# A change to a kernel

A Trainium2 kernel in raw Bass. Each change is traced through the code before it is run; then its result is given, and at the end why.

## The inputs

From the reference program:

~~~python
D_MODEL = 1024
BATCH = 1
SEQ = 512
DEPTH = 2
N_HEADS = 16
N_KV_HEADS = 2
HEAD_DIM = 64
GROUP = N_HEADS // N_KV_HEADS
ROT_DIM = HEAD_DIM // 4
ROPE_THETA = 500000.0
WINDOW = 128
BLOCK = 128
CONV_CH = D_MODEL // 2
CONV_WIDTH = 31
D_FF = -(-(8 * D_MODEL) // (3 * 256)) * 256
EPS = 1e-6
Q_W = N_HEADS * HEAD_DIM
KV_W = N_KV_HEADS * HEAD_DIM
IN_W = Q_W + 2 * KV_W + 2 * CONV_CH + 2 * D_MODEL
SPLITS = tuple(int(s) for s in np.cumsum([Q_W, KV_W, KV_W, CONV_CH, CONV_CH, D_MODEL])[:])
DEPTH_2 = 1
EXPAND = 2
D_MIX = EXPAND * D_MODEL
D_SSD = D_MIX // 2
D_SB = D_MIX - D_SSD
N_SSD_HEADS = D_SSD // HEAD_DIM
N_SB_HEADS = D_SB // HEAD_DIM
SSD_GROUPS = 2
SSD_STATE = 128
CONV_WIDTH_2 = 4
D_CONV = D_SSD + 2 * SSD_GROUPS * SSD_STATE
SSD_CHUNK = 128
SB_BLOCK = 128
D_FF_2 = -(-8 * D_MODEL // (3 * 256)) * 256
N_MOD = 6
IN_SPLITS = [int(s) for s in np.cumsum([D_SSD, D_CONV, N_SSD_HEADS, D_SB, D_SB])]
D_IN_PROJ = IN_SPLITS[-1] + D_SB
def setup_inputs(seed=0):
    out = dict(first_inputs(seed))
    for name, value in second_inputs(seed + 1).items():
        if name != "x":
            out[name + "_2"] = value
    return out
def setup_inputs(seed=0):
    import zlib
    import numpy as np
    out = dict(_drawn_inputs(seed))
    spreads = {}
    factors = {'norm_mix': 4.391,
     'q_norm': 8.0,
     'k_norm': 8.0,
     'sinks': 8.0,
     'conv_b': 2.93,
     'conv_ln_g': 5.027,
     'conv_ln_b': 5.571,
     'norm_ffn': 2.827,
     'b_ada_2': 5.878,
     'norm1_w_2': 8.0,
     'conv_b_2': 64.0,
     'd_skip_2': 200.0,
     'ssd_norm_w_2': 173.07,
     'q_norm_w_2': 80.627,
     'k_norm_w_2': 86.918,
     'norm2_w_2': 22.727}
    for name, (base, spread) in spreads.items():
        noise = np.random.default_rng([zlib.crc32(name.encode()), seed]).standard_normal(out[name].shape)
        drawn = base * np.exp(spread * noise) if base else spread * noise
        out[name] = __import__('jax').numpy.asarray(drawn.astype(out[name].dtype))
    for name, factor in factors.items():
        out[name] = (out[name] * factor).astype(out[name].dtype)
    return out
~~~

## The kernel

This version passes the check below. Parts that the changes do not touch are left out, as marked.

~~~python
import concourse.bass as bass
from concourse import mybir
from contextlib import ExitStack
F32, F32R, BF16, I32 = mybir.dt.float32, mybir.dt.float32r, mybir.dt.bfloat16, mybir.dt.int32
ACT, ALU = mybir.ActivationFunctionType, mybir.AluOpType
AX = mybir.AxisListType
P, T, D = 128, 512, 1024
KT = D // P
BLK = T // P
DEPTH = 2
HD, NH = 64, 16
FT = 22
CT, TAPS = 4, 31
EPS = 1e-6
NEG = -1.0e30
# ... lines 16 to 22 stand in the diff
    at, out = 0, {}
    for name, width in spec:
        out[name] = (at, width)
        at += width
    return out, at
LAYER_PARAMS, LAYER_COLS = columns([("norm_mix", KT), ("norm_ffn", KT), ("qk_gain", 9), ("sink", NH),
                                    ("conv_w", CT * TAPS), ("conv_b", CT), ("ln_g", CT), ("ln_b", CT)])
XT = 12
# ... lines 31 to 36 left out
def build(nc, x_t, stream, ada, params, consts, masks, out_t):
    ctx = ExitStack()
    with ctx:
# ... lines 40 to 47 left out
        hh, hl = sb("hh", [P, KT, T], F32R), sb("hl", [P, KT, T], F32R)
        raw = sb("raw", [P, RR, D])
        wh, wl = sb("wh", [P, RW, D], F32R), sb("wl", [P, RW, D], F32R)
        tmp = sb("tmp", [P, 6, T])
# ... lines 52 to 54 left out
        rstd, root = sb("rstd", [P, T]), sb("root", [P, T])
# ... lines 56 to 59 left out
        eps, q_gain, neg_a = small[:, 0:1], small[:, 1:2], small[:, 2:3]
# ... lines 61 to 84 left out
        with ExitStack() as region:
            xc = sb("xc", [P, XT, T], F32, region)
# ... lines 87 to 90 left out
            with ExitStack() as before_heads:
                bn = sb("bn", [P, 2, BLK, P], F32, before_heads)
                xd = sb("xd", [P, D], F32, before_heads)
                pre = sb("pre", [P, 2, T + 3], F32, before_heads)
                dt_t = sb("dt_t", [P, T], F32, before_heads)
                to_end, whole = sb("to_end", [P, BLK, NH], F32, before_heads), sb("whole", [P, BLK, NH], F32, before_heads)
            sb("under_v2", [P, BLK, D], F32, region)
            acs_t = sb("acs_t", [P, T], F32, region)
            dt_acs = sb("dt_acs", [P, 2, BLK, NH], F32, region)
        with ExitStack() as region:
            sh_ = sb("ssd_h", [P, KT, T], F32R, region)
            sp1 = sb("sp1", [P, 2048], F32, region)
            sl_ = sb("ssd_l", [P, KT, T], F32R, region)
            q2, k2 = sb("q2", [P, KT, T], F32, region), sb("k2", [P, KT, T], F32, region)
            v2 = sb("v2", [P, BLK, D], F32, region)
            ls1 = sb("ls1", [P, 1280], F32, region)
        bank = ctx.enter_context(nc.psum_tensor("bank", [P, 8, T], F32))
# ... lines 108 to 122 left out
        used = stage("used")
# ... lines 124 to 126 left out
        root_ready, rstd_ready = stage("root_ready"), stage("rstd_ready")
        hh_ready, hl_ready = stage("hh_ready"), stage("hl_ready")
        x_new = stage("x_new")
        lin_free = stage("lin_free")
# ... lines 131 to 142 left out
        ada_used, mod_sum, mod_ready, cond_ready = (stage(n) for n in ("ada_used", "mod_sum", "mod_ready", "cond_ready"))
        xn_ready, gained = stage("xn_ready"), stage("gained")
        xc_conv, xc_ready = stage("xc_conv"), stage("xc_ready")
        dt_log, neg_a_ready, dt_ready, dt_turned, dt_acs_ready = (stage(n) for n in ("dt_log", "neg_a_ready", "dt_ready", "dt_turned", "dt_acs_ready"))
        end_ready, end_diff, end_exp = stage("end_ready"), stage("end_diff"), stage("end_exp")
        cb_ready, cb_out, bn_turned, bn_out = (stage(n) for n in ("cb_ready", "cb_out", "bn_turned", "bn_out"))
        xs_turned, xg_ready, xd_ready, state_ready, state_out = (stage(n) for n in ("xs_turned", "xg_ready", "xd_ready", "state_ready", "state_out"))
        run_ready, run_diff, run_exp, diff_exp = (stage(n) for n in ("run_ready", "run_diff", "run_exp", "diff_exp"))
        within_ready, across_ready, y_ready, y_out = (stage(n) for n in ("within_ready", "across_ready", "y_ready", "y_out"))
        y_normed, ssdh_ready, ssdl_ready = (stage(n) for n in ("y_normed", "ssdh_ready", "ssdl_ready"))
        blocks_ready, head_root, head_rstd, qk2_normed, v2_turned, v2_out = (stage(n) for n in ("blocks_ready", "head_root", "head_rstd", "qk2_normed", "v2_turned", "v2_out"))
# ... lines 154 to 164 left out
        ssd_added = stage("ssd_added")
# ... lines 166 to 168 left out
        def par_m(name, j=0, n=1, rows=P):
            at = DEPTH * LAYER_COLS + MIX_PARAMS[name][0] + j
            return par[0:rows, at:at + n]
# ... lines 172 to 174 left out
        ident, ones, swap, halves = cst_of("ident"), cst_of("ones"), cst_of("swap"), cst_of("halves")
# ... lines 176 to 180 left out
        M_Q = [9, 10, 13, 16, 18, 20, 22, 24]
        M_SWAP = [11, 14, 17, 19, 21, 23, 25, 27]
        EARLY_GATES = 3
        CO_FROM = 16 - EARLY_GATES
# ... lines 185 to 209 stand in the diff
        block = ctx.enter_context(nc.Block())
        @block.sync
        def _(sp):
            sp.dma_start(par[:, :], params).then_inc(params_in, 16)
# ... lines 214 to 232 left out
        def _(pool):
            def rest(c, slot, raw_slot):
                pool.wait_ge(hi_ready, c + 1)
                nc.gpsimd.tensor_tensor(wl[:, slot, :], raw[:, raw_slot, :], wh[:, slot, :].bitcast(F32),
                                        ALU.subtract).then_inc(lo_ready, 1)
# ... lines 238 to 249 left out
            def tap(l, j):
                w, acc, product = par_l(l, "conv_w", j), conv[:, 0, :], th[:, 0, 6 + j % 2, :]
# ... lines 252 to 260 left out
                    nc.gpsimd.tensor_scalar(acc, acc, 0.5, par_l(l, "conv_b"), ALU.mult, ALU.add).then_inc(pool_conv, 1)
# ... lines 262 to 277 left out
        def _(act):
            links = [0]
            def link(instruction):
                links[0] += 1
                instruction.then_inc(act_linked, 1)
                act.wait_ge(act_linked, links[0])
            af = nc.scalar.activation
            n_chunks = N_CHUNKS
            def round_chunk(c, wait_used=True):
                if isinstance(c, int) and c >= n_chunks:
                    return
                return round_slot(c, c % RW, c % RR, 16 * (c // RR + 1), wait_used)
# ... lines 290 to 298 left out
            def root_of(item, dst, src, mean):
                act.wait_ge(sq_used, item)
                af(dst, src, ACT.Sqrt, bias=eps[0:src.shape[0], :], scale=mean).then_inc(root_ready, 1)
# ... lines 302 to 310 left out
            for l in range(DEPTH):
# ... lines 312 to 351 left out
                def exps(g):
# ... lines 353 to 358 left out
                    for i in range(4):
                        kv, at = i // 2, n * NH + 2 * (2 * j + i % 2) + i // 2
                        af(prob[:, g % 2, i, lo:], bank[:, b + kv, (i % 2) * 2 * P + lo:(i % 2 + 1) * 2 * P], ACT.Exp,
                           bias=neg_max[:, g % 2, i:i + 1], scale=q_scale[:, at:at + 1], accum_out=den[:, g % 2, i:i + 1])
# ... lines 363 to 409 left out
                for t in range(KT):
                    act.wait_ge(used, c0 + C_WO + t + 1)
# ... lines 412 to 414 left out
                    af(hh[:, t, :], x[:, t, :], ACT.Copy, scale=par_l(l, "norm_ffn", t)).then_inc(hh_ready, 1)
                root_of_sum(2 * l + 2)
                cg, mg, pg = c0 + C_GU, l * M_LAYER + M_GU, l * FT
                with act.Fori(0, FT // 2) as i:
                    for p in range(2):
                        s = (cg + 2 * p) % RW
                        act.wait_ge(lin_free, i * 4 + (mg + 2 * p + 1))
                        af(tmp[:, 2 + p, :], tmp[:, 2 + p, :], ACT.Silu).then_inc(ffn_silu, 1)
                        round_slot(i * 4 + (cg + 2 * p + RW), s, s % RR, i * 32 + 16 * ((cg + 2 * p + RW) // RR + 1))
                        act.wait_ge(ffn_act, i * 2 + (pg + p + 1))
                        af(ah[:, bass.ts(i * 2 + p, T)], tmp[:, 4 + p, :], ACT.Copy).then_inc(ah_ready, 1)
# ... lines 426 to 431 left out
                act.wait_ge(used, c0 + C_DN)
# ... lines 433 to 438 left out
            def rounded_tiles(nu, shift):
                n = nu - N1
                for t in range(KT):
                    act.wait_ge(xn_ready, 8 * n + t + 1)
                    bias = {} if shift is None else {"bias": mod[:, shift + t:shift + t + 1]}
                    af(hh[:, t, :], tmp[:, 2 + t % 4, :], ACT.Copy if shift is None else ACT.Identity, **bias).then_inc(hh_ready, 1)
            link(af(touched[:, :], eps[:, :], ACT.Sqrt))
# ... lines 446 to 448 left out
            round_chunk(CB + RW - 1)
            root_of_sum(N1 + 1)
            act.wait_ge(mod_ready, 2)
            rounded_tiles(N1, 0)
# ... lines 453 to 485 stand in the diff
                    act.wait_ge(v2_turned, t - 1)
                af(v_tmp[t % 2][:, :], bank[:, 6, :], ACT.Copy).then_inc(v2_copied, 1)
                round_chunk(CB + B_V + t + RW)
            def put_v(t):
                act.wait_ge(v2_turned, t + 1)
                af(v2[:, :, t * P:t * P + P], bank[:, 7, :].rearrange("p (a b) -> p a b", a=BLK), ACT.Copy).then_inc(v2_out, 1)
            for t in range(KT):
                for e in range(2):
                    act.wait_ge(run_diff, 2 * t + e + 1)
                    af(within[t % 2][e], within[t % 2][e], ACT.Exp).then_inc(diff_exp, 1)
# ... lines 496 to 498 left out
                for e in range(2):
                    af(across[e], bank[:, e, :], ACT.Exp).then_inc(run_exp, 1)
                if t:
                    if t == 1:
                        act.wait_ge(state_out, 3)
# ... lines 504 to 516 stand in the diff
            def head_root_of(j):
                act.wait_ge(sq_used, SB + S_HEADS + j + 1)
                if j >= 2:
# ... lines 520 to 535 stand in the diff
            for t in range(PAIRS):
                for e in range(2):
                    for p in range(2):
                        act.wait_ge(abs_ready, 4 * t + 2 * e + p + 1)
                        af(log1p[e][:, part_at[p]], log1p[e][:, part_at[p]], ACT.Exp, scale=-1.0).then_inc(log_exp, 1)
                for e in range(2):
                    for p in range(2):
                        act.wait_ge(log_exp, 4 * t + 2 * e + p + 1)
                        af(log1p[e][:, part_at[p]], log1p[e][:, part_at[p]], ACT.Ln, bias=1.0).then_inc(log1p_ready, 1)
                if t:
                    heads_out(t - 1)
                for e in range(2):
                    for p in range(2):
                        if p == 0:
# ... lines 550 to 556 stand in the diff
                        round_chunk(CB + B_WO + m + RW)
            heads_out(PAIRS - 1)
            link(af(touched[:, :], eps[:, :], ACT.Sqrt))
            act.wait_ge(mod_ready, 4)
            for t in range(KT):
                act.wait_ge(x_new, XN + t + 1)
                square(SB + S_NORM2 + t, x[:, t, :])
                af(x_gained[:, t, :], x[:, t, :], ACT.Copy, scale=mod_gain[:, 1, t:t + 1]).then_inc(gained, 1)
# ... lines 565 to 568 left out
            with act.Fori(0, FT // 2) as i:
                for p in range(2):
# ... lines 571 to 573 left out
                    af(tmp[:, 2 + p, :], tmp[:, 2 + p, :], ACT.Silu).then_inc(ffn_silu, 1)
                    round_slot(i * 4 + (cg + 2 * p + 1 + RW), (cg + 2 * p + 1) % RW, (cg + 2 * p + 1) % RR, i * 32 + 16 * ((cg + 2 * p + 1 + RW) // RR + 1))
                    act.wait_ge(ffn_act, i * 2 + (pg + p + 1))
                    af(ah[:, bass.ts(i * 2 + p, T)], tmp[:, 4 + p, :], ACT.Copy).then_inc(ah_ready, 1)
# ... lines 578 to 580 left out
        def _(dve):
            links = [0]
            tt, ts, stt = nc.vector.tensor_tensor, nc.vector.tensor_scalar, nc.vector.scalar_tensor_tensor
            roots = [0]
            def link(instruction):
                links[0] += 1
                instruction.then_inc(dve_linked, 1)
                dve.wait_ge(dve_linked, links[0])
            def invert(dst, src):
                roots[0] += 1
                dve.wait_ge(root_ready, roots[0])
                nc.vector.reciprocal(dst, src).then_inc(rstd_ready, 1)
                dve.wait_ge(rstd_ready, roots[0])
            def add_square(item, t):
# ... lines 595 to 597 left out
                if t == 1:
                    tt(root[:, :], tmp[:, item % 2, :], tmp[:, 1 - item % 2, :], ALU.add).then_inc(sq_used, 2)
# ... lines 600 to 608 left out
            for l in range(DEPTH):
# ... lines 610 to 635 left out
                def taps(n):
                    for t, j in own[tapped[0]:tapped[0] + n]:
                        w, acc = par_l(l, "conv_w", t * TAPS + j), bank[:, 4 + t, :]
# ... lines 639 to 842 left out
                for a in range(24):
                    j, kk = a // KT, a % KT
                    dve.wait_ge(ada_in[a % 2], 16 * (12 * l + a // 2 + 1))
                    w, c_k, acc = ada_w[:, a % 2, :], cond[:, kk:kk + 1], ada_acc[:, j, :]
                    if kk:
                        stt(acc, w, c_k, acc, ALU.mult, ALU.add).then_inc(ada_used, 1)
                    else:
                        ts(acc, w, c_k, None, ALU.mult).then_inc(ada_used, 1)
                    dve.wait_ge(ada_used, 24 * l + a + 1)
                if l + 1 == DEPTH:
                    dve.wait_ge(mod_ready, 1)
                    modulation_gain(0)
                for t in range(KT):
                    if t < KT - 1:
                        dve.wait_ge(down_ready, (KT - 1) * l + t + 1)
                    else:
                        dve.wait_ge(used, c0 + C_LAYER)
# ... lines 860 to 866 left out
                else:
                    for t in (4, 6):
                        dve.wait_ge(sq_ready, SB + S_NORM1 + t + 2)
# ... lines 870 to 872 left out
            def rests_of(nu, first, rest):
# ... lines 874 to 876 left out
                for t in range(KT):
                    if t + 2 < KT:
                        if t >= 2:
                            dve.wait_ge(hl_ready, 8 * nu + t - 1)
# ... lines 881 to 884 left out
                    rest(t).then_inc(hl_ready, 1)
            invert(bank[:, 5, :], bank[:, 5, :])
            rests_of(N1, lambda t: stt(tmp[:, 2 + t % 4, :], x[:, t, :], mod_gain[:, 0, t:t + 1], bank[:, 5, :], ALU.mult, ALU.mult),
                     lambda t: stt(hl[:, t, :], tmp[:, 2 + t % 4, :], mod[:, t:t + 1], hh[:, t, :].bitcast(F32), ALU.add, ALU.subtract))
            tt(mod[:, 24:48], bank[:, 6, 0:24], par_m("b_ada", 24, 24), ALU.add).then_inc(mod_ready, 1)
# ... lines 890 to 923 stand in the diff
                                 keep.unsqueeze(1).to_broadcast([P, BLK, P]), ALU.mult).then_inc(cb_out, 1)
            for u in range(8):
                b, hf = u // 2, u % 2
                dve.wait_ge(xs_turned, u + 1)
                tt(xg[:, b, hf * T:hf * T + T].rearrange("p (a b) -> p a b", b=HD),
                                   bank[:, 4 + u % 4, :].rearrange("p (a b) -> p a b", b=HD),
                                   dt_n[:, b, 8 * hf:8 * hf + 8].unsqueeze(2).to_broadcast([P, 8, HD]), ALU.mult).then_inc(xg_ready, 1)
            dve.wait_ge(end_exp, 1)
# ... lines 932 to 934 left out
            for b in range(3):
                if b:
                    dve.wait_ge(state_ready, b)
                tt(heads_of(xd[:, :]), heads_of(xg[:, b, :]), per_head(to_end[:, b, :]), ALU.mult).then_inc(xd_ready, 1)
# ... lines 939 to 947 left out
            def run_differences(t):
# ... lines 949 to 951 left out
                for e in range(2):
                    h, dst = 2 * t + e, within[t % 2][e]
                    link(tt(blocks_of(dst), blocks_of(bank[:, e, :]), acs_n[:, :, h].unsqueeze(2).to_broadcast([P, BLK, P]), ALU.subtract))
                    ts(dst, dst, 0.0, None, ALU.min).then_inc(run_diff, 1)
            def finish_y(t):
# ... lines 957 to 962 stand in the diff
                g = t // 4
                for e in range(2):
                    dve.wait_ge(diff_exp, 2 * t + e + 1)
                    tt(within[t % 2][e], within[t % 2][e], cb[:, g, :], ALU.mult).then_inc(within_ready, 1)
                for e in range(2):
                    dve.wait_ge(run_exp, 2 * t + e + 1)
                    tt(across[e], across[e], xc[:, 10 + g, :], ALU.mult).then_inc(across_ready, 1)
                if t:
# ... lines 971 to 986 stand in the diff
                nc.vector.reciprocal(tmp[:, 2 + i % 2, :], tmp[:, 2 + i % 2, :]).then_inc(head_rstd, 1)
                dve.wait_ge(head_rstd, i + 1)
                stt(dst, dst, gain, tmp[:, 2 + i % 2, :], ALU.mult, ALU.mult).then_inc(qk2_normed, 1)
            nc.vector.memset(minus_ones, -1.0)
            link(nc.vector.memset(head_blocks, 0.0))
# ... lines 992 to 1009 stand in the diff
            def softplus(t, e, p):
                dve.wait_ge(log1p_ready, 4 * t + 2 * e + p + 1)
                if t:
                    dve.wait_ge(o_ready, t)
                stt(soft[e][:, part_at[p]], logit[e][p], 0.0, log1p[e][:, part_at[p]], ALU.max, ALU.add).then_inc(soft_ready, 1)
# ... lines 1015 to 1023 left out
            def heads_out(t):
                dve.wait_ge(oh_ready, t + 1)
                tt(hl[:, t, :], bank[:, 7, :], hh[:, t, :].bitcast(F32), ALU.subtract).then_inc(ol_ready, 1)
# ... lines 1027 to 1042 left out
            for t in range(KT):
                dve.wait_ge(used, CB + B_WO + KT + t + 1)
                stt(x[:, t, :], bank[:, (MB + M_OUT + t) % 4, :], mod[:, 16 + t:17 + t], x[:, t, :], ALU.mult, ALU.add).then_inc(x_new, 1)
                if t < KT - 1:
                    add_square(SB + S_NORM2, t)
            dve.wait_ge(root_ready, RB + 4)
# ... lines 1049 to 1073 left out
        def _(pe):
            mm = nc.tensor.matmul
# ... lines 1076 to 1080 left out
            def tile(c, slot, b, xh, xl, before=lambda kk: None):
                pe.wait_ge(lo_ready, c + 1)
                for kk in range(KT):
                    before(kk)
                    last = three(bank[:, b, :], slot, kk, xh[:, kk, :], xl[:, kk, :], kk == 0, kk == KT - 1)
                last.then_inc(used, 1)
# ... lines 1087 to 1104 left out
            def four_tiles(c, banks, before):
                for kk in range(6):
                    before(kk)
                    for s, b in enumerate(banks):
                        if kk == 0:
                            pe.wait_ge(lo_ready, c + s + 1)
                        three(bank[:, b, :], (c + s) % RW, kk, hh[:, kk, :], hl[:, kk, :], kk == 0, False)
                before(6)
                before(7)
                for s, b in enumerate(banks):
                    for kk in (6, 7):
                        last = three(bank[:, b, :], (c + s) % RW, kk, hh[:, kk, :], hl[:, kk, :], False, kk == 7)
                    last.then_inc(used, 1)
            pe.wait_ge(consts_in, 16)
            for l in range(DEPTH):
                c0, m0, s0 = l * C_LAYER, l * M_LAYER, l * SQ_LAYER
                def lin(c, m, before=lambda kk: None):
                    if m >= 4:
                        pe.wait_ge(lin_free, m0 + m - 3)
                    elif l:
                        pe.wait_ge(x_new, 16 * l - 8 + m + 1)
                        if m == 0:
                            pe.wait_ge(mod_ready, l)
                    tile(c, c % RW, m % 4, hh, hl, before)
# ... lines 1129 to 1269 left out
                for s in range(4):
                    pe.wait_ge(x_new, 16 * l + 4 + (M_GU + s) % 4 + 1)
                    tile(cg + s, (cg + s) % RW, (M_GU + s) % 4, hh, hl,
                         (lambda kk: pe.wait_ge(hl_ready, 16 * l + 8 + kk + 1)) if s == 0 else lambda kk: None)
# ... lines 1274 to 1279 left out
                pe.wait_ge(root_ready, ROOTS * l + 5)
                def down(c, slot, at, start, stop, banks_free=None):
# ... lines 1282 to 1288 left out
                    last.then_inc(used, 1)
# ... lines 1290 to 1297 left out
            turn = nc.tensor.transpose
            pe.wait_ge(x_new, XN - 8 + 5)
            for t in range(4):
                pe.wait_ge(sq_ready, SB + S_NORM1 + t + 1)
                mm(bank[:, 4, :], ones, norm1_squares[t], start=t == 0, stop=False).then_inc(sq_used, 2)
            pe.wait_ge(square_sums, 3)
            mm(bank[:, 4, :], ones, norm1_squares[4], start=False, stop=True).then_inc(sum_ready, 1)
            modulation(DEPTH - 1, 6)
            def lin(c, m, before=lambda kk: None):
# ... lines 1307 to 1315 stand in the diff
                    pe.wait_ge(xg_ready, u - 3)
                for i in range(4):
                    last = turn(bank[:, 4 + u % 4, i * P:i * P + P], xc[:, 4 * hf + i, b * P:b * P + P], ident)
                last.then_inc(xs_turned, 1)
            def states(b):
                pe.wait_ge(xd_ready, b + 1)
                if b >= 2:
                    pe.wait_ge(state_out, b - 1)
                if b == 0:
                    pe.wait_ge(xg_ready, 8)
                for g in range(2):
                    last = mm(bank[:, 4 + 2 * (b % 2) + g, :], bn[:, g, b, :], xd[:, g * T:g * T + T], start=True, stop=True)
# ... lines 1328 to 1372 stand in the diff
                for e, rows in enumerate(head_rows):
                    at = rows.start + 2 * t + e
                    last = mm(bank[:, e, :], ident[rows, at:at + 1].to_broadcast([NH, P]), acs_t[rows, :], start=True, stop=True)
                last.then_inc(run_ready, 1)
            def sum_y(t):
                sum_squares(SB + S_SSD + t, bank[:, 4 + t // 4, :], ones, t % 4 == 0, t % 4 == 3)
            def turn_v(t):
                pe.wait_ge(v2_copied, t + 1)
                if t:
                    pe.wait_ge(v2_out, t)
                for b in range(BLK):
                    last = turn(bank[:, 7, b * P:b * P + P], v_tmp[t % 2][:, b * P:b * P + P], ident)
                last.then_inc(v2_turned, 1)
            def half_v(h):
# ... lines 1387 to 1396 left out
                if h % 2:
                    last.then_inc(used, 1)
            halves_of = [slice(0, HD), slice(HD, P)]
            running(0)
            for t in range(KT):
                half_v(2 * t)
                if t + 1 < KT:
                    running(t + 1)
                if t:
                    turn_v(t - 1)
# ... lines 1407 to 1412 stand in the diff
                for b in range(BLK):
                    at = slice(b * P, b * P + P)
                    for e, half in enumerate(halves_of):
                        mm(bank[half, 2 + t % 2, at], xg[:, b, t * P + e * HD:t * P + e * HD + HD], within[t % 2][e][:, at],
                           start=b == 0, stop=b == 0, skip_group_check=True)
                pe.wait_ge(across_ready, 2 * t + 2)
                for b in range(1, BLK):
                    at = slice(b * P, b * P + P)
                    for e, half in enumerate(halves_of):
                        last = mm(bank[half, 2 + t % 2, at], carried[:, b - 1, t * P + e * HD:t * P + e * HD + HD], across[e][:, at],
                                  start=False, stop=True, skip_group_check=True)
# ... lines 1424 to 1446 stand in the diff
                t, kk = n // KT, n % KT
                c = CB + B_WO + t
# ... lines 1449 to 1455 stand in the diff
                        pe.wait_ge(v2_out, KT)
# ... lines 1457 to 1466 stand in the diff
                    pe.wait_ge(qk2_normed, 16)
                    pe.wait_ge(lin_free, MB + M_OUT)
                else:
# ... lines 1470 to 1502 left out
            def values(t):
# ... lines 1504 to 1506 left out
                else:
                    pe.wait_ge(ssd_added, 2)
                for j in range(BLK):
                    for e, half in enumerate(halves_of):
                        at = SB_AT[j]
                        last = mm(bank[half, 7, j * P:T], v2[:, j, t * P + e * HD:t * P + e * HD + HD], soft[e][:, at:at + T - j * P],
# ... lines 1513 to 1525 stand in the diff
            for t in range(KT):
                if t < 4:
                    pe.wait_ge(weight_ready, 2 * NH)
                else:
                    pe.wait_ge(x_new, XN + t - 3)
                c = CB + B_WO + KT + t
                tile(c, c % RW, (MB + M_OUT + t) % 4, hh, hl, (lambda kk: pe.wait_ge(ol_ready, kk + 1)) if t == 0 else lambda kk: None)
            pe.wait_ge(sq_used, SB + S_NORM2 + KT - 1)
            mm(bank[:, 4, :], ones, root[:, :], start=True, stop=False)
            pe.wait_ge(sq_ready, SB + S_NORM2 + KT)
            mm(bank[:, 4, :], ones, tmp[:, (SB + S_NORM2 + KT - 1) % 2, :], start=False, stop=True).then_inc(sum_ready, 1)
            pe.wait_ge(x_new, XN + 8)
            cg, pg = CB + B_GU, DEPTH * FT
            four_tiles(cg, list(range(4)), lambda kk: pe.wait_ge(hl_ready, 8 * N2 + kk + 1))
# ... lines 1540 to 1543 left out
            pe.wait_ge(root_ready, RB + 4)
# ... lines 1545 to 1552 left out
def arrange(inputs):
# ... lines 1554 to 1557 left out
    def tiles(w):
        kt, nt = w.shape[0] // P, w.shape[1] // P
        return w.reshape(kt, P, nt, P).transpose(2, 1, 0, 3).reshape(nt, P, kt * P)
# ... lines 1561 to 1564 left out
    chunks, cols = [], []
    for l in range(DEPTH):
        w = f["w_in"][l]
        at = np.cumsum([0, NH * HD, P, P, CT * P, CT * P, D, D])
        wq, wk, wv, wu, wug, wga, wgb = (w[:, a:b] for a, b in zip(at[:-1], at[1:]))
        co = tiles(f["w_conv_out"][l][:, pairs]).reshape(4, 2, P, CT * P).transpose(0, 2, 1, 3).reshape(4, P, D)
        gu = f["w_gate_up"][l]
        chunks += [weave(tiles(wug), tiles(wu)), tiles(wk), tiles(wq[:, pairs]), tiles(wv), tiles(wga[:, pairs]), tiles(wgb[:, pairs]),
                   co, tiles(f["w_out"][l][pairs]), weave(tiles(gu[:, :FT * P]), tiles(gu[:, FT * P:])),
                   f["w_down"][l].reshape(FT, P, D)]
        two = lambda g: np.concatenate([g, g])[:, None]
        cols += [col(f["norm_mix"][l]), col(f["norm_ffn"][l]), two(f["k_norm"][l]), np.repeat(two(f["q_norm"][l]), 8, axis=1),
                 np.broadcast_to(f["sinks"][l][None], (P, NH)),
                 f["conv_w"][l].reshape(TAPS, CT, P).transpose(2, 1, 0).reshape(P, CT * TAPS),
                 col(f["conv_b"][l]), col(f["conv_ln_g"][l]), col(f["conv_ln_b"][l])]
    w = f["w_in_2"][0]
    at = np.cumsum([0, D, XT * P, NH, D, D, D])
# ... lines 1582 to 1588 stand in the diff
             f["conv_w_2"][0].reshape(4, XT, P).transpose(2, 1, 0).reshape(P, XT * 4), col(f["conv_b_2"][0]),
             few(f["dt_bias_2"][0]), few(f["a_log_2"][0]), col(np.repeat(f["d_skip_2"][0], HD)), col(f["ssd_norm_w_2"][0]),
             two(f["q_norm_w_2"][0]), two(f["k_norm_w_2"][0])]
    stream = np.concatenate(chunks)
# ... lines 1593 to 1641 left out
~~~

## The check

Each version is built for the chip and then run in the instruction-level simulator with its race detector on. The run must end, and the outputs must be finite and agree with the reference within bounds. A version can fail by a data race, a semaphore race, a deadlock, NaN or inf, wrong values, a read of memory that it has not written, or a refusal by the build. The simulator fills memory that was never written with NaN and refuses most reads of bytes that still belong to an earlier tile.

## Change 1, to the kernel above

~~~diff
--- before.py
+++ after.py
@@ -16,7 +16,7 @@
 RW, RR = 4, 2
 C_U, C_K, C_Q, C_V, C_GATE, C_CO, C_WO, C_GU, C_DN = 0, 8, 9, 17, 18, 34, 38, 46, 90
 C_LAYER = 112
-B_XBC, B_DT, B_Z, B_V, B_Q, B_K, B_WO, B_GU, B_DN = 0, 12, 13, 21, 29, 37, 45, 61, 105
+B_DT, B_XBC, B_Z, B_V, B_Q, B_K, B_WO, B_GU, B_DN = 0, 1, 13, 21, 29, 37, 45, 61, 105
 C_BLOCK2 = C_LAYER * DEPTH
 N_CHUNKS = C_BLOCK2 + 127
 def columns(spec):
@@ -185,25 +185,30 @@
         ROOTS = 5
         KSUM, QSUM = 4, 16
         CB, MB, SB, RB = C_BLOCK2, DEPTH * M_LAYER, DEPTH * SQ_LAYER, ROOTS * DEPTH
-        M_XBC, M_DT, M_Z, M_SQ, M_OUT = 0, 12, 13, 21, 37
+        M_DT, M_XBC, M_Z, M_SQ, M_OUT = 0, 1, 13, 21, 37
         S_NORM1, S_SSD, S_HEADS, S_NORM2 = 0, 8, 16, 32
         N1, N2 = 2 * DEPTH, 2 * DEPTH + 1
         XN = 16 * DEPTH
-        SSD_FIRST, SSD_STEP = 2, 6
+        SSD_EARLY, SSD_STEP = 14, 6
         TAPS_U, TAPS_Q = [0, 0, 4, 5, 5, 5], [5, 3, 3, 6, 6, 6, 6, 6]
         LN_TMP = [0, 1, 4, 5]
         PAIRS = NH // 2
+        def ssd_blocks(t):
+            return range(SSD_EARLY, 22) if t == 0 else range(SSD_STEP * t + 16, SSD_STEP * t + 22)
         def ssd_tile_after(t, i):
-            n = SSD_FIRST * KT + SSD_STEP * t + i + 1
+            n = ssd_blocks(t)[i] + 1
             return n // KT - 1 if n % KT == 0 else None
         v_tmp = [root, rstd]
         within = [[tmp[:, 2, :], tmp[:, 3, :]], [cos, sin]]
         across = [tmp[:, 4, :], tmp[:, 5, :]]
-        SQUARES_AFTER = {0: [], 1: [], 2: [], 3: [0], 4: [1, 2], 5: [3, 4]}
-        ROOTS_AT = {0: [], 1: [], 9: [7, 8]} | {i: [i - 2] for i in range(2, 9)}
-        NORMS_AT = {0: [], 1: [], 2: [], 3: [0], 4: [1, 2], 9: [7, 8]} | {i: [i - 2] for i in range(5, 9)}
+        SQUARES_AFTER = {0: [], 1: [], 2: [0], 3: [1, 2]}
+        EARLY_ROOT = {i: [i - 2] for i in range(4, 14)}
+        LATE_ROOT = {2: [0], 3: [1], 13: [12], 14: [13], 15: [14]}
+        NORMS_AT = {0: [], 1: [], 13: [11, 12]} | {i: [i - 2] for i in range(2, 13)}
         SSD_BANK = {1: 7}
         MG2 = MB + M_OUT
+        END_AT = 2 * BLK * NH
+        acc_of = lambda i: bank[:, 4 + i % 3, :]
         norm1_squares = [tmp[:, i, :] for i in range(6)] + [root[:, :], rstd[:, :]]
         def group(g):
             return g % 4, g // 4
@@ -453,33 +458,33 @@
             af(neg_a[:, :], par_m("a_log"), ACT.Exp).then_inc(neg_a_ready, 1)
             def silu_xc(i):
                 act.wait_ge(xc_conv, i + 1)
-                af(xc[:, i, :], xc[:, i, :], ACT.Silu, bias=par_m("conv_b", i)).then_inc(xc_ready, 1)
-            for i in range(XT):
-                act.wait_ge(used, CB + B_XBC + i + 1)
-                round_chunk(CB + B_XBC + i + RW)
-                if i >= 2:
-                    silu_xc(i - 2)
+                af(xc[:, i, :], acc_of(i), ACT.Silu, bias=par_m("conv_b", i)).then_inc(xc_ready, 1)
+            for i in range(XT + 1):
+                act.wait_ge(used, CB + B_DT + i + 1)
+                round_chunk(CB + B_DT + i + RW)
+                if i == 3:
+                    act.wait_ge(lin_free, MB + M_DT + 1)
+                    link(af(acs_t[:, :], dt_t[:, :], ACT.Abs))
+                    link(af(acs_t[:, :], acs_t[:, :], ACT.Exp, scale=-1.0))
+                    af(acs_t[:, :], acs_t[:, :], ACT.Ln, bias=1.0).then_inc(dt_log, 1)
+                if i == 11:
+                    act.wait_ge(end_diff, 1)
+                    af(whole[:, :, :].rearrange("p a b -> p (a b)"), bank[:, 7, END_AT:END_AT + BLK * NH], ACT.Exp)
+                    af(to_end[:, :, :], to_end[:, :, :], ACT.Exp).then_inc(end_exp, 1)
+                if i >= 3:
+                    silu_xc(i - 3)
             silu_xc(XT - 2)
             silu_xc(XT - 1)
-            round_chunk(CB + B_DT + RW)
-            act.wait_ge(lin_free, MB + M_DT + 1)
-            link(af(acs_t[:, :], dt_t[:, :], ACT.Abs))
-            link(af(acs_t[:, :], acs_t[:, :], ACT.Exp, scale=-1.0))
-            af(acs_t[:, :], acs_t[:, :], ACT.Ln, bias=1.0).then_inc(dt_log, 1)
             for t in range(KT):
                 act.wait_ge(used, CB + B_Z + t + 1)
                 round_chunk(CB + B_Z + t + RW)
-                if t == 3:
-                    act.wait_ge(end_ready, 1)
-                    af(whole[:, :, :].rearrange("p a b -> p (a b)"), bank[:, 5, 0:BLK * NH], ACT.Exp)
-                    act.wait_ge(end_diff, 1)
-                    af(to_end[:, :, :], to_end[:, :, :], ACT.Exp).then_inc(end_exp, 1)
-                    for g in range(2):
-                        act.wait_ge(bn_turned, g + 1)
-                        af(bn[:, g, :, :].rearrange("p a b -> p (a b)"), bank[:, 4 + 3 * g, :], ACT.Copy).then_inc(bn_out, 1)
                 if t == 0:
                     act.wait_ge(lin_free, MB + M_Z)
                 af(z[:, t, :], bank[:, (MB + M_Z + t) % 4, :], ACT.Silu).then_inc(lin_free, 1)
+                if t == 0:
+                    for g in range(2):
+                        act.wait_ge(bn_turned, g + 1)
+                        af(bn[:, g, :, :].rearrange("p a b -> p (a b)"), bank[:, 4 + g, :], ACT.Copy).then_inc(bn_out, 1)
             def copy_v(t):
                 act.wait_ge(used, CB + B_V + t + 1)
                 if t >= 2:
@@ -504,13 +509,13 @@
                     put_v(t - 1)
                     act.wait_ge(y_out, t)
                     square(SB + S_SSD + t - 1, z[:, t - 1, :])
+                if t == 5:
+                    root_of(SB + S_SSD + 4, bank[:, 4, :], bank[:, 4, :], 1.0 / (D // 2))
             copy_v(KT - 1)
             act.wait_ge(y_out, KT)
             square(SB + S_SSD + KT - 1, z[:, KT - 1, :])
             put_v(KT - 1)
-            root_of(SB + S_SSD + 4, root[:, :], bank[:, 4, :], 1.0 / (D // 2))
-            act.wait_ge(rstd_ready, RB + 2)
-            root_of(SB + S_SSD + 8, root[:, :], bank[:, 5, :], 1.0 / (D // 2))
+            root_of(SB + S_SSD + 8, bank[:, 5, :], bank[:, 5, :], 1.0 / (D // 2))
             for t in range(KT):
                 act.wait_ge(y_normed, t + 1)
                 af(sh_[:, t, :], z[:, t, :], ACT.Copy).then_inc(ssdh_ready, 1)
@@ -520,16 +525,17 @@
                     act.wait_ge(qk2_normed, j - 1)
                 af(tmp[:, 2 + j % 2, :], bank[:, 4 + j % 2, :], ACT.Sqrt, bias=eps[:, :], scale=1.0 / HD).then_inc(head_root, 1)
             for i in range(16):
+                for j in EARLY_ROOT.get(i, []):
+                    head_root_of(j)
                 act.wait_ge(used, CB + B_Q + i + 1)
                 round_chunk(CB + B_Q + i + RW)
                 act.wait_ge(lin_free, MB + M_SQ + i + 1)
                 square(SB + S_HEADS + i, q2[:, i, :] if i < 8 else k2[:, i - 8, :])
-                for j in ROOTS_AT.get(i, [i - 1]):
+                for j in LATE_ROOT.get(i, []):
                     head_root_of(j)
             head_root_of(15)
-            for t in range(SSD_FIRST):
-                act.wait_ge(used, CB + B_WO + t + 1)
-                round_chunk(CB + B_WO + t + RW)
+            act.wait_ge(used, CB + B_WO + 1)
+            round_chunk(CB + B_WO + RW)
             def heads_out(t):
                 act.wait_ge(o_ready, t + 1)
                 af(hh[:, t, :], bank[:, 7, :], ACT.Copy).then_inc(oh_ready, 1)
@@ -550,7 +556,7 @@
                             act.wait_ge(suffix_ready, 4 * t + 2 * e + 1)
                         act.wait_ge(cum_ready, 4 * t + 2 * e + p + 1)
                         af(soft[e][:, part_at[p]], logit[e][p], ACT.Exp).then_inc(weight_ready, 1)
-                for i in range(SSD_STEP):
+                for i in range(len(ssd_blocks(t))):
                     m = ssd_tile_after(t, i)
                     if m is not None:
                         act.wait_ge(used, CB + B_WO + m + 1)
@@ -890,34 +896,37 @@
             dve.wait_ge(mod_ready, 3)
             modulation_gain(1)
             link(nc.vector.memset(pre[:, :, 0:3], 0.0))
+            dve.wait_ge(used, CB + B_DT + 1)
+            ts(dt_t[:, :], bank[:, (MB + M_DT) % 4, :], par_m("dt_bias"), None, ALU.add).then_inc(lin_free, 1)
+            dt_n, acs_n = dt_acs[:, 0, :, :], dt_acs[:, 1, :, :]
             for i in range(XT):
-                s = i % 2
+                s, acc = i % 2, acc_of(i)
                 dve.wait_ge(used, CB + B_XBC + i + 1)
                 nc.vector.tensor_copy(pre[:, s, 3:], bank[:, (MB + M_XBC + i) % 4, :]).then_inc(lin_free, 1)
                 dve.wait_ge(lin_free, MB + M_XBC + i + 1)
-                link(ts(xc[:, i, :], pre[:, s, 0:T], par_m("conv_w", 4 * i), None, ALU.mult))
+                if i >= 3:
+                    dve.wait_ge(xc_ready, i - 2)
+                link(ts(acc, pre[:, s, 0:T], par_m("conv_w", 4 * i), None, ALU.mult))
                 for j in range(1, 4):
-                    last = stt(xc[:, i, :], pre[:, s, j:j + T], par_m("conv_w", 4 * i + j), xc[:, i, :], ALU.mult, ALU.add)
+                    last = stt(acc, pre[:, s, j:j + T], par_m("conv_w", 4 * i + j), acc, ALU.mult, ALU.add)
                     if j < 3:
                         link(last)
                 last.then_inc(xc_conv, 1)
-            dve.wait_ge(used, CB + B_DT + 1)
-            ts(dt_t[:, :], bank[:, (MB + M_DT) % 4, :], par_m("dt_bias"), None, ALU.add).then_inc(lin_free, 1)
-            dve.wait_ge(dt_log, 1)
-            dve.wait_ge(lin_free, MB + M_DT + 1)
-            link(stt(dt_t[:, :], dt_t[:, :], 0.0, acs_t[:, :], ALU.max, ALU.add))
-            dve.wait_ge(neg_a_ready, 1)
-            link(ts(neg_a[:, :], neg_a[:, :], -1.0, None, ALU.mult))
-            link(ts(tmp[:, 2, :], dt_t[:, :], neg_a[:, :], None, ALU.mult))
-            for b in range(BLK):
-                last = nc.vector.tensor_tensor_scan(acs_t[:, b * P:b * P + P], ones, tmp[:, 2, b * P:b * P + P], 0.0, ALU.mult, ALU.add)
-            last.then_inc(dt_ready, 1)
-            dve.wait_ge(dt_turned, 1)
-            nc.vector.tensor_copy(dt_acs[:, :, :, :].rearrange("p a b c -> p (a b c)"), bank[:, 4, 0:2 * BLK * NH]).then_inc(dt_acs_ready, 1)
-            dve.wait_ge(dt_acs_ready, 1)
-            dt_n, acs_n = dt_acs[:, 0, :, :], dt_acs[:, 1, :, :]
-            dve.wait_ge(end_ready, 1)
-            tt(to_end[:, :, :].rearrange("p a b -> p (a b)"), bank[:, 5, 0:BLK * NH], acs_n.rearrange("p a b -> p (a b)"), ALU.subtract).then_inc(end_diff, 1)
+                if i == 2:
+                    dve.wait_ge(dt_log, 1)
+                    link(stt(dt_t[:, :], dt_t[:, :], 0.0, acs_t[:, :], ALU.max, ALU.add))
+                    dve.wait_ge(neg_a_ready, 1)
+                    link(ts(neg_a[:, :], neg_a[:, :], -1.0, None, ALU.mult))
+                    link(ts(tmp[:, 2, :], dt_t[:, :], neg_a[:, :], None, ALU.mult))
+                    for b in range(BLK):
+                        last = nc.vector.tensor_tensor_scan(acs_t[:, b * P:b * P + P], ones, tmp[:, 2, b * P:b * P + P], 0.0, ALU.mult, ALU.add)
+                    last.then_inc(dt_ready, 1)
+                if i == 5:
+                    dve.wait_ge(dt_turned, 1)
+                    nc.vector.tensor_copy(dt_acs[:, :, :, :].rearrange("p a b c -> p (a b c)"), bank[:, 7, 0:2 * BLK * NH]).then_inc(dt_acs_ready, 1)
+                if i == 8:
+                    dve.wait_ge(end_ready, 1)
+                    tt(to_end[:, :, :].rearrange("p a b -> p (a b)"), bank[:, 7, END_AT:END_AT + BLK * NH], acs_n.rearrange("p a b -> p (a b)"), ALU.subtract).then_inc(end_diff, 1)
             for g in range(2):
                 dve.wait_ge(cb_ready, g + 1)
                 tt(cb[:, g, :].rearrange("p (a b) -> p a b", a=BLK), bank[:, 6, :].rearrange("p (a b) -> p a b", a=BLK) if g == 0 else bank[:, 7, :].rearrange("p (a b) -> p a b", a=BLK),
@@ -957,6 +966,8 @@
                 dve.wait_ge(y_ready, t + 1)
                 link(stt(xc[:, t, :], xc[:, t, :], par_m("d_skip", t), bank[:, 2 + t % 2, :], ALU.mult, ALU.add))
                 tt(z[:, t, :], z[:, t, :], xc[:, t, :], ALU.mult).then_inc(y_out, 1)
+            def normed_y(t):
+                stt(z[:, t, :], z[:, t, :], par_m("ssd_norm", t), bank[:, 4 + t // 4, :], ALU.mult, ALU.mult).then_inc(y_normed, 1)
             run_differences(0)
             dve.wait_ge(cb_out, 2)
             for t in range(KT):
@@ -971,16 +982,15 @@
                     finish_y(t - 1)
                 if t + 1 < KT:
                     run_differences(t + 1)
+                if t == 5:
+                    invert(bank[:, 4, :], bank[:, 4, :])
+                if t >= 6:
+                    normed_y(2 * t - 12)
+                    normed_y(2 * t - 11)
             finish_y(KT - 1)
-            dve.wait_ge(y_out, KT)
-            dve.wait_ge(v2_turned, KT)
-            invert(rstd[:, :], root[:, :])
-            invert(tmp[:, 2, :], root[:, :])
-            for t in range(KT):
-                stt(z[:, t, :], z[:, t, :], par_m("ssd_norm", t), rstd[:, :] if t < 4 else tmp[:, 2, :], ALU.mult, ALU.mult).then_inc(y_normed, 1)
-            for t in range(KT):
-                dve.wait_ge(ssdh_ready, t + 1)
-                tt(sl_[:, t, :], z[:, t, :], sh_[:, t, :].bitcast(F32), ALU.subtract).then_inc(ssdl_ready, 1)
+            invert(bank[:, 5, :], bank[:, 5, :])
+            for t in range(4, KT):
+                normed_y(t)
             def norm_head(i):
                 dst, gain = (q2[:, i, :], q_gain[:, :]) if i < 8 else (k2[:, i - 8, :], par_m("k_gain"))
                 dve.wait_ge(head_root, i + 1)
@@ -992,18 +1002,20 @@
             link(nc.vector.memset(head_blocks[0:HD, 0:HD], 1.0))
             nc.vector.memset(head_blocks[HD:P, HD:P], 1.0).then_inc(blocks_ready, 1)
             dve.wait_ge(lin_free, MB + M_SQ)
-            dve.wait_ge(ssdl_ready, KT)
             for i in range(16):
+                if i < KT:
+                    dve.wait_ge(ssdh_ready, i + 1)
+                    tt(sl_[:, i, :], z[:, i, :], sh_[:, i, :].bitcast(F32), ALU.subtract).then_inc(ssdl_ready, 1)
+                    dve.wait_ge(ssdl_ready, i + 1)
                 dve.wait_ge(used, CB + B_Q + i + 1)
-                nc.vector.tensor_copy(q2[:, i, :] if i < 8 else k2[:, i - 8, :], bank[:, (MB + M_SQ + i) % 4, :]).then_inc(lin_free, 1)
+                nc.vector.tensor_copy(q2[:, i, :] if i < 8 else k2[:, i - 8, :], bank[:, (MB + M_SQ + 1 + i) % 4, :]).then_inc(lin_free, 1)
                 for j in NORMS_AT.get(i, [i - 1]):
                     norm_head(j)
             def add_ssd(t):
                 dve.wait_ge(used, CB + B_WO + t + 1)
                 stt(x[:, t, :], bank[:, SSD_BANK.get(t, 6), :], mod[:, 16 + t:17 + t], x[:, t, :], ALU.mult, ALU.add).then_inc(ssd_added, 1)
+            norm_head(15)
             add_ssd(0)
-            norm_head(15)
-            add_ssd(1)
             def absolute(t, e, p):
                 dve.wait_ge(logit_ready, 2 * t + e + 1)
                 ts(log1p[e][:, part_at[p]].bitcast(I32), logit[e][p].bitcast(I32), 0x7FFFFFFF, None, ALU.bitwise_and).then_inc(abs_ready, 1)
@@ -1307,9 +1319,19 @@
                 pe.wait_ge(lin_free, m - 3)
                 tile(c, c % RW, m % 4, hh, hl, before)
             pe.wait_ge(x_new, XN)
-            four_tiles(CB + B_XBC, [(MB + i) % 4 for i in range(4)], lambda kk: pe.wait_ge(hl_ready, 8 * N1 + kk + 1))
+            four_tiles(CB + B_DT, [(MB + i) % 4 for i in range(4)], lambda kk: pe.wait_ge(hl_ready, 8 * N1 + kk + 1))
             for i in range(4, XT + 1):
-                lin(CB + B_XBC + i, MB + i)
+                if i == 7:
+                    pe.wait_ge(dt_ready, 1)
+                    for w, src in enumerate((dt_t[0:NH, :], acs_t[0:NH, :])):
+                        for b in range(BLK):
+                            last = turn(bank[:, 7, (w * BLK + b) * NH:(w * BLK + b + 1) * NH], src[:, b * P:b * P + P], ident[0:NH, 0:NH])
+                    last.then_inc(dt_turned, 1)
+                if i == 9:
+                    pe.wait_ge(dt_acs_ready, 1)
+                    mm(bank[:, 7, END_AT:END_AT + BLK * NH], ident[:, P - 1:P].to_broadcast([P, P]),
+                       dt_acs[:, 1, :, :].rearrange("p a b -> p (a b)"), start=True, stop=True).then_inc(end_ready, 1)
+                lin(CB + B_DT + i, MB + i)
             def turn_xs(u):
                 b, hf = u // 2, u % 2
                 if u >= 4:
@@ -1328,45 +1350,32 @@
                 last.then_inc(state_ready, 1)
             for t in range(KT):
                 if t == 1:
-                    pe.wait_ge(dt_ready, 1)
-                    pe.wait_ge(root_ready, RB + 1)
-                    for w, src in enumerate((dt_t[0:NH, :], acs_t[0:NH, :])):
+                    pe.wait_ge(xc_ready, XT)
+                    for g in range(2):
                         for b in range(BLK):
-                            last = turn(bank[:, 4, (w * BLK + b) * NH:(w * BLK + b + 1) * NH], src[:, b * P:b * P + P], ident[0:NH, 0:NH])
-                    last.then_inc(dt_turned, 1)
-                    pe.wait_ge(xc_ready, XT)
+                            last = turn(bank[:, 4 + g, b * P:b * P + P], xc[:, 8 + g, b * P:b * P + P], ident)
+                        last.then_inc(bn_turned, 1)
+                    pe.wait_ge(end_exp, 1)
                     for g in range(2):
                         for b in range(BLK):
                             at = slice(b * P, b * P + P)
                             last = mm(bank[:, 6 + g, at], xc[:, 8 + g, at], xc[:, 10 + g, at], start=True, stop=True)
                         last.then_inc(cb_ready, 1)
                 if t == 2:
-                    pe.wait_ge(dt_acs_ready, 1)
-                    pe.wait_ge(mod_ready, 2)
-                    mm(bank[:, 5, 0:BLK * NH], ident[:, P - 1:P].to_broadcast([P, P]),
-                                        dt_acs[:, 1, :, :].rearrange("p a b -> p (a b)"), start=True, stop=True).then_inc(end_ready, 1)
-                    for g in range(2):
-                        if g:
-                            pe.wait_ge(cb_out, 2)
-                        for b in range(BLK):
-                            last = turn(bank[:, 4 + 3 * g, b * P:b * P + P], xc[:, 8 + g, b * P:b * P + P], ident)
-                        last.then_inc(bn_turned, 1)
-                if t == 4:
                     pe.wait_ge(bn_out, 2)
-                    pe.wait_ge(end_exp, 1)
+                    pe.wait_ge(cb_out, 2)
                     for u in range(4):
                         turn_xs(u)
-                if t == 5:
+                if t == 3:
                     for u in range(4, 8):
                         turn_xs(u)
-                if t in (6, 7):
-                    states(t - 6)
+                if t in (4, 5, 6):
+                    states(t - 4)
                 lin(CB + B_Z + t, MB + M_Z + t)
-            states(2)
             head_rows = [slice(0, NH), slice(HD, HD + NH)]
             def running(t):
                 if t == 0:
-                    pe.wait_ge(lin_free, MB + M_SQ)
+                    pe.wait_ge(lin_free, MB + M_SQ - 1)
                 else:
                     pe.wait_ge(run_diff, 2 * t)
                     pe.wait_ge(run_exp, 2 * t)
@@ -1407,6 +1416,7 @@
                 half_v(2 * t + 1)
                 if t == 0:
                     pe.wait_ge(state_out, 3)
+                    pe.wait_ge(lin_free, MB + M_SQ)
                 if t >= 2:
                     pe.wait_ge(y_out, t - 1)
                 pe.wait_ge(within_ready, 2 * t + 2)
@@ -1424,23 +1434,26 @@
                 last.then_inc(y_ready, 1)
                 if t:
                     sum_y(t - 1)
-            sum_y(KT - 1)
-            turn_v(KT - 1)
             def head_squares(i):
                 if i == 0:
                     pe.wait_ge(blocks_ready, 1)
                 if i >= 2:
                     pe.wait_ge(head_root, i - 1)
                 sum_squares(SB + S_HEADS + i, bank[:, 4 + i % 2, :], head_blocks, True, True)
+            def last_y(kk):
+                if kk == 4:
+                    sum_y(KT - 1)
+                    turn_v(KT - 1)
             for i in range(16):
-                if i < 4:
-                    pe.wait_ge(y_out, KT)
+                if i == 0:
+                    pe.wait_ge(run_diff, NH)
                     pe.wait_ge(run_exp, NH)
-                    pe.wait_ge(lin_free, MB + M_SQ)
-                else:
+                if i in (2, 3):
+                    pe.wait_ge(y_out, KT - 3 + i)
+                if i >= 4:
                     pe.wait_ge(lin_free, MB + M_SQ + i - 3)
                 c = CB + B_Q + i
-                tile(c, c % RW, (MB + M_SQ + i) % 4, hh, hl)
+                tile(c, c % RW, (MB + M_SQ + 1 + i) % 4, hh, hl, last_y if i == 0 else lambda kk: None)
                 for j in SQUARES_AFTER.get(i, [i - 1]):
                     head_squares(j)
             def ssd_block(n):
@@ -1449,7 +1462,7 @@
                 if kk == 0:
                     pe.wait_ge(lo_ready, c + 1)
                     if t >= 2:
-                        pe.wait_ge(ssd_added, t)
+                        pe.wait_ge(ssd_added, t if t > 2 else 1)
                     else:
                         pe.wait_ge(ssdl_ready, KT)
                     if t == 1:
@@ -1457,10 +1470,10 @@
                 last = three(bank[:, SSD_BANK.get(t, 6), :], c % RW, kk, sh_[:, kk, :], sl_[:, kk, :], kk == 0, kk == KT - 1)
                 if kk == KT - 1:
                     last.then_inc(used, 1)
-            for n in range(4):
+            for n in range(6):
                 ssd_block(n)
             head_squares(15)
-            for n in range(4, 2 * KT):
+            for n in range(6, SSD_EARLY):
                 ssd_block(n)
             def logits(t):
                 if t == 0:
@@ -1513,13 +1526,12 @@
                                   start=j == 0, stop=j == 3)
                 last.then_inc(o_ready, 1)
             for t in range(PAIRS):
-                n = SSD_FIRST * KT + SSD_STEP * t
                 logits(t)
                 cover = 4 if ssd_tile_after(t, 3) is not None else 2
-                for i in range(SSD_STEP):
+                for i, n in enumerate(ssd_blocks(t)):
                     if i == cover and t:
                         values(t - 1)
-                    ssd_block(n + i)
+                    ssd_block(n)
                 later_sums(2 * t)
                 later_sums(2 * t + 1)
             values(PAIRS - 1)
@@ -1582,7 +1594,7 @@
     wz, wxbc, wdt, wq, wk, wv = (w[:, a:b] for a, b in zip(at[:-1], at[1:]))
     wdt = np.concatenate([wdt, np.zeros((D, HD - NH), w.dtype)] * 2, axis=1)
     wo = f["w_out_2"][0].reshape(2, KT, P, KT, P).transpose(0, 3, 2, 1, 4).reshape(16, P, D)
-    chunks += [tiles(wxbc), tiles(wdt), tiles(wz), tiles(wv), tiles(wq), tiles(wk), wo,
+    chunks += [tiles(wdt), tiles(wxbc), tiles(wz), tiles(wv), tiles(wq), tiles(wk), wo,
                weave(tiles(f["w_gate_2"][0]), tiles(f["w_up_2"][0])), f["w_down_2"][0].reshape(FT, P, D)]
     few = lambda v: np.concatenate([v, np.zeros(HD - NH, v.dtype)] * 2)[:, None]
     cols += [col(f["c_2"][0]), col(f["b_ada_2"][0]), col(f["norm1_w_2"][0]), col(f["norm2_w_2"][0]),
~~~

### Trace

**Step 1, hunks in order.**
- Constants: B_DT=0, B_XBC=1.
- M_DT=0, M_XBC=1. `ssd_blocks`, the root and norm tables, `END_AT`=128 and `acc_of` (banks 4, 5, 6) are new.
- ACT conv phase: SiLU from PSUM into xc. The dt logs move to i==3, the `whole`/`to_end` exps to i==11, the bn copies to z tile 0 (banks 4, 5).
- ACT y phase: sqrt in place in bank 4 at t==5, and in bank 5 after the loop.
- ACT heads: `EARLY_ROOT`/`LATE_ROOT`, one SSD rounding fewer up front, `len(ssd_blocks(t))`.
- DVE conv: dt first, taps in PSUM, dt work at i==2, 5, 8 (bank 7).
- DVE y phase: `normed_y` for tiles 0..3 moved inside the loop. The waits y_out KT and v2_turned KT go.
- DVE heads: `sl_` woven in, bank shift +1, add_ssd(1) no longer explicit.
- PE: dt transposes at i==7, end matmul at i==9, bn/xs/states moved earlier, running(0) one count earlier, the last sum_y/turn_v inside Q tile 0, new Q waits, SSD block split 6/8/8 and then 6 each.
- Host: `wdt` first.

**Step 2, chunk and count order.** The host puts wdt at chunk CB and wxbc at CB+1..12. The PE runs CB+0..12 with m=MB+0..12. DVE adds lin_free for dt (MB+1), then for conv i (MB+i+2), and it waits `MB + M_XBC + i + 1`, the same number. The ACT loop of 13 trips rounds CB+4..CB+16, and z continues at CB+17.

**Step 3, conv accumulators.** Can DVE overwrite an accumulator not yet read? At i=3 bank 4 is reused, and `dve.wait_ge(xc_ready, i - 2)` demands silu_xc(0). At i=11 it demands 9, which is silu_xc(8), issued by ACT at its i=11. ACT trips 3..12 do silus 0..9, and the two explicit calls do 10 and 11. Each tap reads `pre` from SBUF and at most one PSUM input, which is legal for VectorE, and writes fp32. The taps are linked. Banks 5 and 6 held the norm1 rstd and modulation sums; DVE itself read both earlier in its queue and then linked a memset.

**Step 4, dt chain and deadlock.** DVE i=2 waits dt_log. ACT gives it at i=3, before silu 0, after four tiles are used and lin_free is MB+1. DVE then posts dt_ready. PE i==7 needs it, having issued tiles 4, 5 and 6, the last needing only lin_free MB+3. DVE i=5 uses tile 6, issued before the transposes, then waits dt_turned. PE i==9 waits dt_acs_ready from that trip. DVE i=8 uses tile 9, issued after the end matmul. ACT i=11 waits end_diff from DVE i=8, which needs silu 5, done at ACT i=8. No cycle.

Does the removed `dve.wait_ge(dt_acs_ready, 1)` expose a same-engine read? end_ready follows the PE's own wait for dt_acs_ready, so i==8 is covered.

**Step 5, bank 7.** The transposes fill columns 0..127, and DVE copies them before dt_acs_ready. The end matmul fills 128..191. DVE reads first, then ACT through end_diff. The cb matmul into bank 7 waits `end_exp`. The `whole` read precedes that increment in the FIFO of ACT, a queue the Trainium skill ("PSUM — Partial Sum Buffer") calls strict FIFO.

**Step 6, bn, cb, xs, states.** PE t=1 waits xc_ready 12, so all accumulators are drained, and bn goes to banks 4, 5. ACT copies them after z tile 0, which was issued at t=0. PE t=2 waits bn_out 2 and cb_out 2 before banks 4..7. Trips u=4..7 wait xg_ready 1..4. states(0) waits xg_ready 8. states(2) reuses banks 4, 5 after state_out 1. DVE's work there depends on no later z tile. half_v's own waits are left out.

**Step 7, running(0) one tile early.** It writes banks 0, 1 after lin_free MB+20, so z tile 7 in bank (MB+20)%4 may still be read. M_LAYER is left out. With MB%4==2 that bank is 2, z tile 6 is in bank 1, and Q tile 0 starts at (MB+22)%4=0. The separate choices (`M_SQ - 1`, the shift +1, waits at i 2 and 3 for y_out 7 and 8) agree only with that residue. The bank 2 write of y t=0 gained `pe.wait_ge(lin_free, MB + M_SQ)`. The residue itself cannot be shown from printed lines.

**Step 8, Q tiles against y.** Tiles 0, 1 need the running banks free: run_diff 16 and run_exp 16 close that. Tile 2 waits y_out 7 (t=6, bank 2), tile 3 waits y_out 8 (t=7, bank 3). At kk==4, sum_y(7) needs ACT's square of z7, which needs DVE's finish_y(7), which needs y_ready 8, already issued. Chunk B_Q was rounded at copy_v(4). No cycle.

**Step 9, in-place roots.** ACT at t=5 waits sq_used SB+12, which PE gave at its t=4. DVE finishes finish_y(4) and run_differences(6) before inverting, and ACT needs only y_out 5. Later sums go to bank 5. normed_y(0..3) changes z only after those squares are consumed. Could `sh_` overwrite live xc? ACT copies it only after y_out 8. The lost v2_turned KT wait is replaced: the second root follows put_v(7), which waits v2_turned 8. head_squares(0) overwrites bank 4 after blocks_ready, later in DVE's queue than every normed_y.

**Step 10, head tables.** Roots run 0@2, 1@3, 2@4 … 11@13, 12@13, 13@14, 14@15, then 15. Norms run 0@2 … 10@12, 11 and 12@13, 13, 14, 15. Squares run 0@2, 1 and 2@3, 3@4 … 14@15, then 15. Middle trip i=8: early root 6 needs square 6, issued after PE tile 7, and qk2_normed 5, from DVE trip 6. At i=13 root 12 needs square 12 after tile 13, and DVE copied tile 13 before its norms. At i=3 square 2 needs head_root 1, from ACT i=2. All met.

**Step 11, SSD blocks.** Counts are 14+8+7·6=64. Tile 1 ends at t=0, i=1; tiles 2..7 at t=1 i=1, t=2 i=3, t=3 i=5, t=5 i=1, t=6 i=3, t=7 i=5. Tile 2 in bank 6 needs only add_ssd(0), hence 1; tile 3 needs 3. DVE's in-loop adds are left out. If they go by ssd_tile_after over SSD_STEP trips, tile 1 at i=1 is found, and values(0) gets ssd_added 2. The count fits.

**Step 12, weighing.** No printed line yields a fault. The riskiest new access is running(0) in banks 0, 1 beside z tile 7, closed by `pe.wait_ge(lin_free, MB + M_SQ - 1)` if MB%4 is 2. The hidden DVE add_ssd loop is the second doubt. The forecast is that the version passes.

Verdict before the run: it passes the check (chance of passing: 83 in 100).

### Result

The version passed the check. It also gave the right result on a Trainium2 chip.

## Why change 1 passed

A near version failed with a data race:

~~~text
PsumBankConflict: PSUM bank conflict (core 0): Activation READ(bank) and the earlier DVE READ(bank) both use PSUM bank 7, partitions 0-31, and nothing orders them: the earlier instruction is DVE instruction #1059 and engine Activation is only synchronized with DVE instructions through #1053.
Prior Instruction I-5013 : DVE TensorTensor wait:S[end_ready]>=1 out=[dt.float32@to_end_set:[[64, 128], [1, 64]]] in=[dt.float32@bank_set+3712:[[4096, 128], [1, 64]], dt.float32@dt_acs_set+64:[[128, 128], [1, 64]]] op=AluOpType.subtract  update:S[end_diff]++1
[cut]
~~~

From that version to this one:

~~~diff
--- before.py
+++ after.py
@@ -469,7 +469,6 @@
                     af(acs_t[:, :], acs_t[:, :], ACT.Ln, bias=1.0).then_inc(dt_log, 1)
                 if i == 11:
-                    act.wait_ge(end_ready, 1)
+                    act.wait_ge(end_diff, 1)
                     af(whole[:, :, :].rearrange("p a b -> p (a b)"), bank[:, 7, END_AT:END_AT + BLK * NH], ACT.Exp)
-                    act.wait_ge(end_diff, 1)
                     af(to_end[:, :, :], to_end[:, :, :], ACT.Exp).then_inc(end_exp, 1)
                 if i >= 3:
~~~

The easiest place to break is PSUM bank 7 at the chunk-state exponentials. One small result there, columns 128 to 191 (`END_AT` = 2·4·16 = 128), has two readers: DVE's subtract into `to_end` and ACT's `Exp` into `whole`. `act.wait_ge(end_diff, 1)` stands before ACT's read. `end_diff` is incremented by the subtract itself, which waited for `end_ready`, so ACT comes after both the matmul and DVE's read.

The near version waited only for `end_ready` before the `whole` read and for `end_diff` after it. Both readers then followed the matmul, but nothing ordered them with each other. The message names the pair: an Activation READ and I-5013, the DVE subtract, whose input `bank_set+3712` is 7·512+128. That is bank 7 at column 128.

The deciding rule is in the message and in the Trainium skill's PSUM page: two engines on one bank and quadrant collide, reads against reads included.

Later, `pe.wait_ge(end_exp, 1)` holds the `cb` matmuls off bank 7 until both readers are done.

In the kernel before the change, ACT's only wait on this chain before it read bank 5 for `whole` was for `end_ready`. There DVE had queued the subtract before the `cb_ready` work, while ACT read at z tile 3. That pair was ordered indirectly: the PE waited for `cb_out` 2, which DVE posts after the subtract, before it issued z tiles 2 and 3, and ACT waited for z tile 3 through `used`.

The trace in hindsight. The forecast was right. Step 5 decided it: "DVE reads first, then ACT through end_diff" is the ordering the near version lacked, though the step did not state that read against read collides. Step 7 rested on an assumed residue of MB modulo 4, since M_LAYER is left out, and step 11 on DVE's unprinted in-loop `add_ssd` calls. Step 6 left `half_v`'s waits unread. Step 3 did not name what frees bank 4 for the first accumulator. The pass settles these doubts for this version in the simulator, and the chip run gave the right result.

To carry over. When a small PSUM result is moved into a bank that two engines both read, check that one reader waits for the other reader's increment, directly or through another engine, and not only for the producer's.
